# A change to a kernel

A Trainium2 kernel in Tile. Each change is traced through the code before it is run; then its result is given, and at the end why.

## The inputs

From the reference program:

~~~python
D_MODEL = 1024
BATCH = 1
SEQ = 512
DEPTH = 2
HEAD_DIM = 64
GRID_W = 64
NA_HEADS = D_MODEL // (4 * HEAD_DIM)
NA_WIN_H = 8
NA_WIN_W = 16
MLA_HEADS = 3 * D_MODEL // (8 * HEAD_DIM)
MLA_Q_LORA = D_MODEL // 4
MLA_KV_LORA = D_MODEL // 8
MLA_NOPE = 64
MLA_ROPE = 32
MLA_V = 64
MLA_BLOCK = 128
SWA_HEADS = 3 * D_MODEL // (8 * HEAD_DIM)
SWA_KV_HEADS = 2
SWA_WINDOW = 128
SWA_BLOCK = 128
ROPE_THETA = 10000.0
N_EXPERTS = 16
EC_CAPACITY = 2
D_EXPERT = D_MODEL
RMS_EPS = 1e-6
NEG_INF = -1e30
A_W = NA_HEADS * HEAD_DIM
B_W = MLA_HEADS * MLA_V
C_W = SWA_HEADS * HEAD_DIM
D_MIX = A_W + B_W + C_W
IN_WIDTHS = (A_W, A_W, A_W,
             MLA_Q_LORA, MLA_KV_LORA, MLA_ROPE,
             SWA_HEADS * HEAD_DIM, SWA_KV_HEADS * HEAD_DIM, SWA_KV_HEADS * HEAD_DIM)
IN_COLS = sum(IN_WIDTHS)
IN_OFFSETS = tuple(int(v) for v in np.cumsum(IN_WIDTHS)[:-1])
kernel_name = 'hybrid_na_mla_swa_ec_encoder'
_drawn_inputs = setup_inputs
def setup_inputs(seed: int = 0) -> dict:
    key = jax.random.key(seed)
    ks = jax.random.split(key, 17)
    f32 = jnp.float32
    def nrm(k, shape, scale):
        return jax.random.normal(k, shape, f32) * scale
    def gain(k, shape):
        return 1.0 + 0.05 * jax.random.normal(k, shape, f32)
    return {
        'x': nrm(ks[0], (BATCH, SEQ, D_MODEL), 1.0),
        'attn_norm': gain(ks[1], (DEPTH, D_MODEL)),
        'w_in': nrm(ks[2], (DEPTH, D_MODEL, IN_COLS), D_MODEL ** -0.5),
        'na_rpb': nrm(ks[3], (DEPTH, NA_HEADS, 2 * NA_WIN_H - 1, 2 * NA_WIN_W - 1), 0.1),
        'mla_q_norm': gain(ks[4], (DEPTH, MLA_Q_LORA)),
        'mla_w_uq': nrm(ks[5], (DEPTH, MLA_Q_LORA, MLA_HEADS * (MLA_NOPE + MLA_ROPE)), MLA_Q_LORA ** -0.5),
        'mla_kv_norm': gain(ks[6], (DEPTH, MLA_KV_LORA)),
        'mla_w_ukv': nrm(ks[7], (DEPTH, MLA_KV_LORA, MLA_HEADS * (MLA_NOPE + MLA_V)), MLA_KV_LORA ** -0.5),
        'swa_sink': nrm(ks[8], (DEPTH, SWA_HEADS), 1.0),
        'group_norm': gain(ks[9], (DEPTH, D_MIX)),
        'w_out': nrm(ks[10], (DEPTH, D_MIX, D_MODEL), D_MIX ** -0.5),
        'ffn_norm': gain(ks[11], (DEPTH, D_MODEL)),
        'w_router': nrm(ks[12], (DEPTH, D_MODEL, N_EXPERTS), D_MODEL ** -0.5),
        'w_gate': nrm(ks[13], (DEPTH, N_EXPERTS, D_MODEL, D_EXPERT), D_MODEL ** -0.5),
        'w_up': nrm(ks[14], (DEPTH, N_EXPERTS, D_MODEL, D_EXPERT), D_MODEL ** -0.5),
        'w_down': nrm(ks[15], (DEPTH, N_EXPERTS, D_EXPERT, D_MODEL), D_EXPERT ** -0.5),
        'final_norm': gain(ks[16], (D_MODEL,)),
    }
def setup_inputs(seed=0):
    import zlib
    import numpy as np
    out = dict(_drawn_inputs(seed))
    spreads = {}
    factors = {'swa_sink': 8.0}
    for name, (base, spread) in spreads.items():
        noise = np.random.default_rng([zlib.crc32(name.encode()), seed]).standard_normal(out[name].shape)
        drawn = base * np.exp(spread * noise) if base else spread * noise
        out[name] = __import__('jax').numpy.asarray(drawn.astype(out[name].dtype))
    for name, factor in factors.items():
        out[name] = (out[name] * factor).astype(out[name].dtype)
    return out
~~~

## The kernel

This version passes the check below. Parts that the changes do not touch are left out, as marked.

~~~python
from contextlib import ExitStack
from types import SimpleNamespace
import numpy as np
import concourse.bass as bass
import concourse.tile as tile
from concourse import mybir
F32 = mybir.dt.float32
F32R = mybir.dt.float32r
BF16 = mybir.dt.bfloat16
AF = mybir.ActivationFunctionType
ALU = mybir.AluOpType
AX = mybir.AxisListType
P = 128
D = 1024
S = 512
NT = S // P
KD = D // P
DEPTH = 2
NEXP = 16
# ... lines 20 to 46 left out
PSB = [2, 1, 1]
KN = {'wol': 0, 'wob': 0, 'woa': 0, 'oa0': 1, 'oan': 2, 'oc': 7, 'gl': 2, 'op': 0, 'fp': 0, 'hp': 8, 'sk': 0, 'tail': 5, 'p0': 0, 'm0': 0, 'm1': 3, 'm2': 0, 'm3': 0, 'l1': 0, 't1': 1, 'ms': [4, 2, 2], 'fv': 0, 'ov': 0, 'b1': 4, 'st': [1, 1, 2, 2, 2], 'pin': 1, 'lp': 0, 'qt': 1, 'qp': 1, 'd0': 0, 'd1': 0, 'd2': 0, 'd3': 0, 'd4': 3, 'd5': 2, 'd6': 3}
EVS = {'inC': [4, 1], 'NA': [5, 3], 'up': [2, 1], 'MLA': [3, 2]}
def build(tc, x, w_in, w_uq, w_ukv, w_out, w_gate, w_up, w_down, pv, wr, cst, nab, fin, out):
    nc = tc.nc
    ctx = ExitStack()
    with ctx:
        const = ctx.enter_context(tc.tile_pool(name="const", bufs=1))
        bpool = ctx.enter_context(tc.tile_pool(name="big", bufs=NB_B))
        spool = ctx.enter_context(tc.tile_pool(name="sm", bufs=1))
# ... lines 57 to 62 left out
        def big(s, dt=F32):
            return bpool.tile([P, 2048], dt, name=nm(s), tag="b")
        CUT = {"cp0": (0, 0, 512, 1), "cp1": (0, 512, 512, 1), "cp2": (0, 1024, 512, 1), "kpn": (0, 1536, 128, 1),
# ... lines 66 to 70 left out
        OWN = {"sb": 2, "PT": 2, "qn": 1, "kn": 1}
        TY, TY0 = 3, NMIX + 320
        cut, turn, tys = [], dict.fromkeys([*CUT, *OWN], 0), {}
        def recut(n):
            cut[:] = [big("cut", F32R if i == 0 else F32) for i in range(n)]
        def sm(s, dt=F32, n=512):
            i, o, w, m = CUT.get(s, (0, 0, 0, 0)) if cut else (0, 0, 0, 0)
            own = OWN.get(s, 0)
            j = turn[s] % (m + own)
            turn[s] += 1
            if j < own:
                return spool.tile([P, 512], dt, name=nm(s), tag=s, bufs=own)
            o += (j - own) * w
            t = cut[i][:, o:o + (n if dt != BF16 else n // 2)]
            return t.bitcast(dt) if dt == BF16 else t
# ... lines 86 to 91 left out
        p_in, p_s, p_t, p_q, p_o = bank("in", 2), bank("S", 2), bank("tr", PSB[0]), bank("trq", 1) if PSB[1] else None, bank("o", PSB[2])
# ... lines 93 to 108 left out
        def hd(ap, n):
            return ap.rearrange("p (h d) -> p h d", h=n)
        def act(o, i, scale=None):
            if scale is None:
                nc.scalar.activation(o, i, AF.Copy)
            else:
                nc.scalar.activation(o, i, AF.Copy, scale=scale)
# ... lines 116 to 119 left out
        def sub(eng, o, i, hi):
            eng.tensor_tensor(o, i, hi.bitcast(F32), op=ALU.subtract)
        def T32(o, i):
            nc.tensor.transpose(o, i, ident)
        def TR(o, i):
            nc.tensor.transpose(o, i, ident_r)
# ... lines 126 to 221 left out
        def pv_unit(o, b, kbs, scores, v_of, softmax):
            PTs = []
            nk = len(kbs) * P
            for a in range(2):
                sp = p_s()
                scores(sp[:, :nk], a, b, kbs)
                sb = sm("sb")
                softmax(sb[:, :nk], sp[:, :nk], a, b)
                pt = p_t()
                for i in range(len(kbs)):
                    T32(pt[:, i * P:(i + 1) * P], sb[:, i * P:(i + 1) * P])
                PT = sm("PT")
                evac(PT[:, :nk], pt[:, :nk])
                PTs.append(PT)
# ... lines 236 to 239 left out
        def group_ssq(sq, acc, first):
            pq = p_t()
# ... lines 242 to 245 left out
            else:
                nc.vector.tensor_tensor(acc, acc, pq[:, :NT], op=ALU.add)
        tq_n = [0]
        def p_tq(dt=F32):
            tq_n[0] += 1
            return p_q(dt) if tq_n[0] % 3 == 0 else p_t(dt)
        BAND = [list(range(max(0, b - 1), min(4, b + 2))) for b in range(NT)]
        def split(raw, wh, wl, eng=None):
            pool_scale(wh, raw)
            sub(eng or nc.vector, wl, raw, wh)
        def open_layer(L):
            self = SimpleNamespace()
            w, hT = {}, {}
            def load(j):
                raw = big("wraw")[:, :1536].rearrange("p (k n) -> p k n", n=384)
                nc.sync.dma_start(raw, w_in[L, j * 512:(j + 1) * 512, 1184:1568].rearrange("(k p) n -> p k n", p=P))
                w[j] = raw, *(big(n, F32R)[:, :1536].rearrange("p (k n) -> p k n", n=384) for n in ("wh", "wl"))
            def transposes(j, bank=p_t):
                tiles = [big("hT", F32R) for _ in range(2)]
                hT[j] = [x.rearrange("p (k t) -> p k t", k=4) for x in tiles]
                for k in range(j * 4, j * 4 + 4):
                    pt = bank()
                    for t in range(NT):
                        T32(pt[:, t * P:(t + 1) * P], h[j][:, t, k % 4 * P:(k % 4 + 1) * P])
# ... lines 270 to 282 left out
            def proj(o, wt, t, k):
                ts = slice(t * P, (t + 1) * P)
                mm3(o, self.hi(k)[:, ts], self.lo(k)[:, ts], *wt, k == 0, k == KD - 1)
# ... lines 286 to 289 left out
        for L in range(DEPTH):
# ... lines 291 to 293 left out
            def load_in(c0, n, L=L):
                raw = big("wraw")[:, :KD * n].rearrange("p (k n) -> p k n", n=n)
                nc.sync.dma_start(raw, w_in[L, :, c0:c0 + n].rearrange("(k p) n -> p k n", p=P))
                wh = big("wh", F32R)
                wl = wh[:, 1024:] if n <= 128 else big("wl", F32R)
                wh = wh[:, :KD * n].rearrange("p (k n) -> p k n", n=n)
                wl = wl[:, :KD * n].rearrange("p (k n) -> p k n", n=n)
                for j in range(2):
                    ks = slice(j * 4, j * 4 + 4)
# ... lines 303 to 316 left out
            nc.sync.dma_start(cut[3][:, :NMIX - NWR], cst[:, NRES:C_TRI])
            nc.sync.dma_start(cut[3][:, NMIX - NWR:NMIX], wr[L])
            swm = cut[3][:, C_SWM - NRES:C_SWM - NRES + 384]
            ropeC, ropeS, mlaC, mlaS = (cut[3][:, o - NRES:o - NRES + NT * d].rearrange("p (t d) -> p t d", d=d)
                                        for o, d in ((C_RC, 64), (C_RS, 64), (C_MC, 32), (C_MS, 32)))
            first.transposes(1, p_t if L == 0 or not KN["t1"] else p_ti)
# ... lines 323 to 327 left out
            for n in range(2):
                for t in range(NT):
                    junk = sm("jk", BF16)
# ... lines 331 to 333 left out
            nc.vector.tensor_tensor(ssq, ssq2[:, :NT], ssq2[:, NT:], op=ALU.add)
            r1 = rstd(ssq, NT, 1.0 / D, "n1")
            r8 = ty("r8", NT)
            nc.vector.tensor_scalar(r8, r1, 0.125, None, op0=ALU.mult)
            MR = big("MR", F32R)
            chl = []
            def latent_units():
                def load():
                    st["wB"] = []
                    for j in range(2):
                        raw = big("wraw")[:, :1664].rearrange("p (k n) -> p k n", n=416)
                        nc.sync.dma_start(raw, w_in[L, j * 512:(j + 1) * 512, 768:1184]
                                          .rearrange("(k p) n -> p k n", p=P))
                        w = [big(n, F32R)[:, :1664].rearrange("p (k n) -> p k n", n=416) for n in ("wh", "wl")]
                        for i in range(2):
                            ks = slice(i * 2, i * 2 + 2)
                            split(raw[:, ks], w[0][:, ks], w[1][:, ks])
                        st["wB"].append(w)
                def tile_(t):
                    if t == 0:
                        st["ssm"] = ty("ssm", 2 * NT)
                        cpb = big("cp")
                        st["cp"] = [cpb[:, i * 512:(i + 1) * 512] for i in range(NT)]
                    o = p_in()
                    for k in range(KD):
# ... lines 359 to 361 left out
                    nc.vector.tensor_scalar(cp[:, :416], o[:, :416], r1[:, t:t + 1], None, op0=ALU.mult)
                    jk = sm("jk", BF16)
# ... lines 364 to 366 left out
                def parts(i):
                    if i == 0:
                        st["MF"] = MF = big("MF")
                        st["cparts"] = [MR[:, 1536:2048], MR[:, 0:512], MR[:, 512:1024]]
                        st["cparts"] += [sm(f"cp{j}", F32R) for j in range(3)]
                    pt = p_t()
                    for t in range(NT):
                        T32(pt[:, t * P:(t + 1) * P], st["cp"][t][:, i * P:(i + 1) * P])
# ... lines 375 to 378 left out
                    chl.append((ch, cl))
                def key_rope(t):
                    kp = sm("kp", n=32)
                    rope(kp.unsqueeze(1), st["cp"][t][:, 384:416].unsqueeze(1), mlaC[:, t], mlaS[:, t], 1, 16)
                    kpn = sm("kpn", F32R, n=P).rearrange("p (j i d) -> p i j d", j=2, i=2)
                    kp2 = kp.unsqueeze(1).to_broadcast([P, 2, 32])
                    act(kpn[:, 0], kp2)
                    sub(nc.vector, kpn[:, 1], kp2, kpn[:, 0])
                    pt = p_q(F32R)
                    TR(pt[:, :P], kpn.rearrange("p i j d -> p j i d"))
                    nc.vector.tensor_copy(kR[:, t * P:(t + 1) * P], pt[:, :P].bitcast(F32))
                def stats():
                    ssm = st["ssm"]
                    sv = ty("mv", 2 * NT)
                    nc.vector.tensor_scalar(sv[:, :NT], ssm[:, :NT], 1.0 / 256, EPS, op0=ALU.mult, op1=ALU.add)
                    nc.vector.tensor_scalar(sv[:, NT:], ssm[:, NT:], 1.0 / 128, EPS, op0=ALU.mult, op1=ALU.add)
                    st["r2"] = rsqrt(sv, 2 * NT, "m")
                    st["rq"] = ty("mrq", NT)
                    nc.vector.tensor_scalar(st["rq"], st["r2"][:, :NT], -MLA_SCALE, None, op0=ALU.mult)
                return ([load], [lambda t=t: tile_(t) for t in range(NT)],
                        [lambda i=i: parts(i) for i in range(3)] + [lambda t=t: key_rope(t) for t in range(NT)]
                        + [stats])
            kR = MR[:, 1024:1536]
            def swap(o, i):
                for a in range(2):
                    nc.gpsimd.dma_start(o[a * 64:(a + 1) * 64], i[(1 - a) * 64:(2 - a) * 64])
            def mv_(kb, c0, n):
                return st["MF"][:, kb * 384 + c0:kb * 384 + c0 + n]
            def load_up(L=L):
                ur = big("uraw")
                uh, ul = big("uh", F32R), big("ul", F32R)
                nc.sync.dma_start(ur[:, :1152].rearrange("p (k n) -> p k n", n=576),
                                  w_uq[L].rearrange("(k p) n -> p k n", p=P))
                nc.sync.dma_start(ur[:, 1152:1920], w_ukv[L])
                split(ur[:, :1920], uh[:, :1920], ul[:, :1920])
                return uh, ul
            def up_unit(t):
                if t == 0:
                    ma, mb, mc = (big("mq", F32R) for _ in range(3))
# ... lines 418 to 424 stand in the diff
                r2, rq = st["r2"], st["rq"]
                nat = st["un"][t % 2]
                qn, qrn = hd(nat[:, :768], 6), hd(nat[:, 768:1536], 6)
                w = sm("w")
                qf = hd(w[:, :192], 6)
                rkv = r2[:, NT + t:NT + t + 1]
                kns = []
                for g in range(2):
                    hs = slice(g * 3, g * 3 + 3)
                    o = p_in()
                    for i in range(2):
                        cs = slice(i * 576 + g * 288, i * 576 + g * 288 + 288)
                        mm3(o[:, :288], chl[i][0][:, ts], chl[i][1][:, ts], uh[:, cs], ul[:, cs], i == 0, i == 1)
                    ov = hd(o[:, :288], 3)
                    act(qn[:, hs, 0:64], ov[:, :, 0:64], rq[:, t:t + 1])
                    act(qf[:, hs], ov[:, :, 64:96], rq[:, t:t + 1])
                    scaled_sub(qn[:, hs, 64:128], ov[:, :, 0:64], rq[:, t:t + 1], qn[:, hs, 0:64])
                    o = p_in()
                    cs = slice(1152 + g * 384, 1152 + g * 384 + 384)
                    mm3(o[:, :384], chl[2][0][:, ts], chl[2][1][:, ts], uh[:, cs], ul[:, cs], True, True)
                    okv = hd(o[:, :384], 3)
                    kn = hd(sm(("kn", "qn", "k3")[(2 * t + g) % 3], F32R, n=384)[:, :384], 3)
                    act(kn[:, :, 0:64], okv[:, :, 0:64], rkv)
                    scaled_sub(kn[:, :, 64:128], okv[:, :, 0:64], rkv, kn[:, :, 0:64])
                    act(hd(mv_(t, g * 192, 192), 3), okv[:, :, 64:128], rkv)
                    kns.append(kn)
                qr = hd(w[:, 256:448], 6)
                rope(qr, qf, mlaC[:, t], mlaS[:, t], 6, 16)
                qv = qrn.rearrange("p h (i d) -> p h i d", i=4)
                qr2 = qr.unsqueeze(2).to_broadcast([P, 6, 2, 32])
                act(qv[:, :, 0:4:3], qr2)
                sub(nc.vector, qv[:, :, 1:3], qr2, qv[:, :, 0:4:3])
                for g, hs in enumerate((range(4), range(4, 6))):
                    pt = p_tq(F32R)[:, :len(hs) * P]
                    for a, hh in enumerate(hs):
                        TR(pt[:, a * P:(a + 1) * P], qn[:, hh])
                    evac(mq[g][0][:, :, ts], hd(pt.bitcast(F32), len(hs)))
                    if t != 1 and t != 2:
                        tt = slice(0, P) if t == 0 else slice(P, S)
                        swap(mq[g][1][:, :, tt], mq[g][0][:, :, tt])
                for p in range(3):
                    pt = p_tq(F32R)
                    for a in range(2):
                        hh = p * 2 + a
                        TR(pt[:, a * P:(a + 1) * P], qrn[:, hh])
                        TR(pt[:, (2 + a) * P:(3 + a) * P], kns[hh // 3][:, hh % 3])
                    evac(mk[p][:, :, :, ts], pt.bitcast(F32).rearrange("p (j h t) -> p j h t", j=2, h=2))
# ... lines 472 to 475 left out
            def out_parts(o, gch, oh, ol, order=None):
                src = o if order is None else order(o)
                g = vec(V_GN, gch)
                ot = sm("ot")
                sq = sm("sq")
                ov, qv = (ot, sq) if order is None else (ot.rearrange("p (r c) -> p r c", r=8),
# ... lines 482 to 484 left out
                pool_scale(oh, ot)
                sub(nc.vector, ol, ot, oh)
                return sq
            ssg = [ty("ssg", NT, bufs=3) for _ in range(3)]
            def mla_unit(pair, b):
                if pair == 0:
                    st["oB"] = p_o()
                def scores(sp, a, b, kbs):
                    bs = slice(b * P, (b + 1) * P)
                    mq, mk = st["mq"][pair // 2], st["mk"]
                    hh = pair % 2 * 2 + a
                    nc.tensor.matmul(sp, mq[0][:, hh, bs], mk[pair][:, 1, a], start=True, stop=False)
                    nc.tensor.matmul(sp, mq[1][:, hh, bs], mk[pair][:, 1, a], start=False, stop=False)
                    nc.tensor.matmul(sp, mk[pair][:, 0, a, bs], kR, start=False, stop=True)
# ... lines 499 to 506 left out
            def mla_fin(b):
                o = st["oB"][:, :384]
                if KN["fv"]:
                    sq = sm("sq")
                    nc.scalar.activation(sq[:, :384], o, AF.Square)
                    oh, ol = sm("qn", F32R)[:, :384], sm("kn", F32R)[:, :384]
                    nc.vector.tensor_tensor(hd(oh, 3), hd(o, 3),
                                            V[:, V_GN + 2:V_GN + 5].unsqueeze(2).to_broadcast([P, 3, P]), op=ALU.mult)
                    for i in range(3):
                        cs = slice(i * P, (i + 1) * P)
                        scaled_sub(ol[:, cs], o[:, cs], vec(V_GN, 2 + i), oh[:, cs])
                else:
                    ot = sm("ot")[:, :384]
                    nc.vector.tensor_tensor(hd(ot, 3), hd(o, 3),
                                            V[:, V_GN + 2:V_GN + 5].unsqueeze(2).to_broadcast([P, 3, P]), op=ALU.mult)
                    sq = sm("sq")
                    nc.scalar.activation(sq[:, :384], o, AF.Square)
                    oh, ol = sm("qn", F32R)[:, :384], sm("kn", F32R)[:, :384]
                    pool_scale(oh, ot)
                    sub(nc.vector, ol, ot, oh)
# ... lines 527 to 531 left out
                return hd(oh, 3), hd(ol, 3), rstd(pq[:, :1], 1, 1.0 / 384, "gB")
            def fin_part(i):
                if i == 0:
                    st["fl"] = sm("qn", F32R), sm("kn", F32R), sm("sq")
                    st["oL"] = [p_in(), p_in()]
                cs = slice(i * P, (i + 1) * P)
                oh, ol, sq = (x[:, cs] for x in st["fl"])
                o = st["oB"][:, cs]
                act(oh, o, vec(V_GN, 2 + i))
                nc.scalar.activation(sq, o, AF.Square)
                scaled_sub(ol, o, vec(V_GN, 2 + i), oh)
                for half in range(2):
                    hs = slice(half * 512, (half + 1) * 512)
                    mm3(st["oL"][half], oh, ol, woB[0][i][:, hs], woB[1][i][:, hs], i == 0, i == 2)
                if i == 2:
# ... lines 547 to 550 left out
                    for half in range(2):
                        hh = h[half][:, NT - 1]
                        nc.vector.scalar_tensor_tensor(hh, st["oL"][half], rg, hh, op0=ALU.mult, op1=ALU.add)
            def swa_proj_units():
                def q(t):
                    if t == 0:
                        st["sq03"] = hd(big("sq03", F32R), 4)
                        st["sqk"] = hd(big("sqk", F32R), 4)
                    ts = slice(t * P, (t + 1) * P)
                    if t % 2 == 0:
                        st["qn"], st["qf"] = big("qn", F32R), big("qf")
                    qn = hd(st["qn"][:, t % 2 * 768:t % 2 * 768 + 768], 6)
                    qf, qr = (hd(st["qf"][:, o:o + 384], 6) for o in (t % 2 * 768, t % 2 * 768 + 384))
                    act(qf, hd(oQ[t][:, :384], 6), r8[:, t:t + 1])
                    rope(qr, qf, ropeC[:, t], ropeS[:, t], 6, 32, st["qf"][:, 1536:1920], nc.vector)
                    act(qn[:, :, 0:64], qr)
                    sub(nc.vector, qn[:, :, 64:128], qr, qn[:, :, 0:64])
                    pt = p_tq(F32R)
                    for a in range(4):
                        TR(pt[:, a * P:(a + 1) * P], qn[:, a])
                    evac(st["sq03"][:, :, ts], hd(pt.bitcast(F32), 4))
                    pt = p_tq(F32R)
                    for a in range(2):
                        TR(pt[:, a * P:(a + 1) * P], qn[:, 4 + a])
                    evac(st["sqk"][:, 0:2, ts], hd(pt[:, :256].bitcast(F32), 2))
                def kv(t):
                    if t == 0:
                        st["skb"] = hd(MR[:, :1024], 2)
                        st["vc"] = sm("vc").rearrange("p (t n) -> p t n", t=4)
                    ts = slice(t * P, (t + 1) * P)
                    o = p_in()
                    for k in range(KD):
                        proj(o[:, :256], (st["wc"][0][:, k], st["wc"][1][:, k]), t, k)
                    w = sm("w")
                    kf = hd(w[:, :128], 2)
                    act(kf, hd(o[:, :128], 2), r1[:, t:t + 1])
                    act(st["vc"][:, t], o[:, 128:256], r1[:, t:t + 1])
                    kr = hd(w[:, 128:256], 2)
                    rope(kr, kf, ropeC[:, t], ropeS[:, t], 2, 32)
                    kn = hd(sm("kn", F32R), 4)
                    act(kn[:, 0:2, 0:64], kr)
                    sub(nc.vector, kn[:, 0:2, 64:128], kr, kn[:, 0:2, 0:64])
# ... lines 593 to 596 left out
                    for a in range(2 if KN["sk"] else 4):
                        TR(pt[:, a * P:(a + 1) * P], kn[:, a])
                    evac(st["sqk"][:, 2:4, ts], hd(pt[:, :256].bitcast(F32), 2))
                    if KN["sk"] == 0:
                        evac(st["skb"][:, :, ts], hd(pt[:, 256:].bitcast(F32), 2))
                    elif KN["sk"] == 1 or t % 2:
                        ts = slice(t * P if KN["sk"] == 1 else (t - 1) * P, (t + 1) * P)
                        swap(st["skb"][:, :, ts], st["sqk"][:, 2:4, ts])
                return [lambda t=t: q(t) for t in range(NT)], [lambda t=t: kv(t) for t in range(NT)]
            def swa_units():
                units = []
                nsink = ty("nsink", NSH)
                nc.vector.tensor_scalar(nsink, V[:, V_SINK:V_SINK + NSH], -1.0, None, op0=ALU.mult)
                for pair in range(3):
                    o_ = [None]
                    def scores(sp, a, b, kbs, pair=pair):
                        bs = slice(b * P, (b + 1) * P)
                        ks = slice(kbs[0] * P, (kbs[-1] + 1) * P)
                        hh = pair * 2 + a
                        q = st["sq03"][:, hh, bs] if hh < 4 else st["sqk"][:, hh - 4, bs]
                        nc.tensor.matmul(sp, q, st["sqk"][:, 2 + hh // 3, ks], start=True, stop=False)
                        nc.tensor.matmul(sp, q, st["skb"][:, hh // 3, ks], start=False, stop=True)
                    def softmax(sb, sp, a, b, pair=pair, nsink=nsink):
                        hh = pair * 2 + a
                        m0 = P if b == 0 else 0
                        negm = ty("negm", 1, bufs=5)
                        nc.vector.tensor_tensor_reduce(sb, sp, swm[:, m0:m0 + sb.shape[1]], scale=-1.0,
                                                       scalar=nsink[:, hh:hh + 1], op0=ALU.add, op1=ALU.min,
# ... lines 625 to 718 left out
            def na_units():
                units = []
                NAV = [(0, 256), (256, 384), (256, 384), (640, 256)]
                for pair in range(2):
# ... lines 723 to 728 left out
                    def softmax(sb, sp, a, b, pair=pair):
                        v0, n = NAV[b]
                        negm = ty("negm", 1, bufs=5)
                        nc.vector.tensor_tensor_reduce(sb, sp, st["bias"][:, a, v0:v0 + n], scale=-1.0, scalar=BIG,
                                                       op0=ALU.add, op1=ALU.min, accum_out=negm)
# ... lines 734 to 736 left out
                    for b in range(NT):
                        def unit(b=b, pair=pair, o_=o_, scores=scores, softmax=softmax):
                            if b == 0:
                                st["bias"] = big("nab")[:, :1792].rearrange("p (h n) -> p h n", h=2)
# ... lines 741 to 743 left out
                                if pair == 0:
                                    oA = big("oA", F32R).rearrange("p (j c t) -> p j c t", j=2, c=2)
# ... lines 746 to 752 left out
                        units.append(unit)
                return units
            def load_out(ch0, n, L=L):
                hs, ls = [], []
                for j in range(0, n, 2):
                    m = min(2, n - j)
                    raw = big("woraw")[:, :m * D].rearrange("p (k n) -> p k n", n=D)
                    nc.sync.dma_start(raw, w_out[L, (ch0 + j) * P:(ch0 + j + m) * P, :]
                                      .rearrange("(k p) n -> p k n", p=P))
                    if m == 2:
                        wh = big("woh", F32R)[:, :m * D].rearrange("p (k n) -> p k n", n=D)
                        wl = big("wol", F32R)[:, :m * D].rearrange("p (k n) -> p k n", n=D)
                    else:
                        both = big("wohl", F32R).rearrange("p (k n) -> p k n", n=D)
                        wh, wl = both[:, 0:1], both[:, 1:2]
                    for i in range(m):
                        if KN["wol"] > 2:
                            w_ = 1024 // KN["wol"]
                            for q in range(KN["wol"]):
                                cs = slice(q * w_, q * w_ + w_)
                                split(raw[:, i, cs], wh[:, i, cs], wl[:, i, cs])
                        elif KN["wol"]:
                            for q in range(2):
                                cs = slice(q * 512, q * 512 + 512)
                                split(raw[:, i, cs], wh[:, i, cs], wl[:, i, cs], nc.gpsimd if KN["wol"] == 1 or q else None)
                        else:
                            split(raw[:, i], wh[:, i], wl[:, i])
                        hs.append(wh[:, i])
                        ls.append(wl[:, i])
                return hs, ls
            def outproj(t, half, oh, ol, wo, rg):
# ... lines 784 to 786 left out
                cs = slice(half * 512, (half + 1) * 512)
                if not KN["ov"]:
                    for i in range(n):
                        mm3(o, oh[:, i], ol[:, i], hs[i][:, cs], ls[i][:, cs], i == 0, i == n - 1)
                    nc.vector.scalar_tensor_tensor(h[half][:, t], o, rg, h[half][:, t], op0=ALU.mult, op1=ALU.add)
                    return
                for i in range(n):
                    nc.tensor.matmul(o, oh[:, i], hs[i][:, cs], start=(i == 0), stop=False)
                    nc.tensor.matmul(o, oh[:, i], ls[i][:, cs], start=False, stop=False)
                for i in range(n):
                    nc.tensor.matmul(o, ol[:, i], hs[i][:, cs], start=False, stop=(i == n - 1))
                nc.vector.scalar_tensor_tensor(h[half][:, t], o, rg, h[half][:, t], op0=ALU.mult, op1=ALU.add)
            def out_units(key, n, ch0, g):
# ... lines 800 to 802 left out
                def unit(t, half):
                    ts = slice(t * P, (t + 1) * P)
# ... lines 805 to 807 left out
            def spread(a, b):
                r = []
                merge([lambda u=u: r.append(u) for u in a], [lambda u=u: r.append(u) for u in b])
# ... lines 811 to 831 left out
            gw = cut[3][:, NMIX - NWR:NMIX].rearrange("p (k e) -> p k e", e=NEXP)
            nc.vector.tensor_tensor(gw, gw, V[:, V_FFN:V_FFN + KD].unsqueeze(2).to_broadcast([P, KD, NEXP]), op=ALU.mult)
            affr = ty("aff", NT * (NEXP + 1)).rearrange("p (t e) -> p t e", e=NEXP + 1)
            aff = affr[:, :, :NEXP]
            def router(t):
                ss = ty("ss2", 2)
                for n in range(2):
                    junk = sm("jk", BF16)
                    nc.scalar.activation(junk, h[n][:, t], AF.Square, accum_out=ss[:, n:n + 1])
                sv = ty("ssv", 1)
                nc.vector.tensor_tensor(sv, ss[:, 0:1], ss[:, 1:2], op=ALU.add)
                r = rstd(sv, 1, 1.0 / D, "n2")
                nc.gpsimd.tensor_copy(affr[:, t, NEXP:], r)
                xT = []
                for half in range(2):
                    pt = p_t()
                    for k in range(4):
                        T32(pt[:, k * P:(k + 1) * P], h[half][:, t, k * P:(k + 1) * P])
                    s = sm("w")
                    act(s, pt)
                    xT.append(s)
# ... lines 853 to 855 left out
                for k in range(KD):
                    nc.tensor.matmul(pl[:, :NEXP], xT[k // 4][:, (k % 4) * P:(k % 4 + 1) * P], gw[:, k],
                                     start=(k == 0), stop=(k == KD - 1))
# ... lines 859 to 861 left out
                nc.vector.tensor_reduce(mx, pl[:, :NEXP], axis=AX.X, op=ALU.max)
                nmx = ty("nmx", 1)
                nc.vector.tensor_scalar(nmx, mx, r, -1.0, op0=ALU.mult, op1=ALU.mult)
                ex = ty("ex", NEXP, bufs=1)
                l = ty("rl16", 1)
                nc.scalar.activation(ex, pl[:, :NEXP], AF.Exp, bias=nmx, scale=r, accum_out=l)
                rl = ty("rrl", 1)
                nc.vector.reciprocal(rl, l)
                nc.vector.tensor_scalar(aff[:, t], ex, rl, None, op0=ALU.mult)
                pa = p_q()
                T32(pa[:NEXP, :P], aff[:, t])
                if t != 1:
                    st["wk"], st["wn"] = (sm("va"), 0) if t == 0 else (st["cand"], CAP)
                wk, wn = st["wk"], st["wn"]
                nc.vector.tensor_copy(wk[:NEXP, wn:wn + P], pa[:NEXP, :P])
                st["wn"] += P
            def top(t):
                wk, wn = st["wk"], st["wn"]
                st["cand"] = cand = sm("va")
                for i in range(CAP // 8):
                    nc.vector.max(cand[:NEXP, i * 8:(i + 1) * 8], wk[:NEXP, :wn])
                    if t == NT - 1:
                        busy(KN["d5"], cand[:NEXP, i * 8:(i + 1) * 8])
                    if i < CAP // 8 - 1:
                        nc.vector.match_replace(wk[:NEXP, :wn], cand[:NEXP, i * 8:(i + 1) * 8], wk[:NEXP, :wn], -1.0)
# ... lines 887 to 911 left out
                        outproj(b - 1, pair, *fin_[:2], woB, fin_[2])
                        if pair == 1:
                            router(b - 1)
                    elif b > 1:
                        top(b - 1)
                    if b == NT - 1 and KN["lp"] and pair:
                        if pair == 1:
                            fin_part(0)
                            fin_part(1)
                        else:
                            with tc.high_priority(offset=KN["lp"]):
                                fin_part(2)
                if b < NT - 1 or not KN["lp"]:
                    fin_ = mla_fin(b)
            if not KN["lp"]:
                for half in range(2):
# ... lines 928 to 933 stand in the diff
            dg = ty("dg", NEXP)
            nc.vector.tensor_scalar(dg[:NEXP, :], ident[:NEXP, :NEXP], cand[:NEXP, CAP - 1:CAP], None, op0=ALU.mult)
            pth = p_t()
            nc.tensor.matmul(pth[:, :NEXP], ones[:NEXP, :], dg[:NEXP, :], start=True, stop=True)
            ge = ty("ge", 2 * NT * NEXP, BF16).rearrange("p (t j e) -> p t j e", t=NT, j=2)
            thb = pth[:, :NEXP].unsqueeze(1).to_broadcast([P, NT, NEXP])
            nc.vector.tensor_tensor(ge[:, :, 0], aff, thb, op=ALU.is_gt)
            nc.vector.tensor_tensor(ge[:, :, 1], aff, thb, op=ALU.is_equal)
            pc = p_q()
            pcv = pc[:, :2 * NT * NEXP].rearrange("p (t j e) -> p t j e", t=NT, j=2)
            nc.tensor.matmul(pc[:, :2 * NT * NEXP], tri_b, ge, start=True, stop=False)
            for u in range(NT - 1):
                n = NT - 1 - u
                nc.tensor.matmul(pcv[:, u + 1:], ones_b, ge[:, u:u + 1].to_broadcast([P, n, 2, NEXP]), start=False, stop=False)
            for u in range(NT):
                nc.tensor.matmul(pcv[:, :, 1], ones_b, ge[:, u:u + 1, 0].to_broadcast([P, NT, NEXP]), start=False,
                                 stop=(u == NT - 1))
            busy(KN["d6"])
            if WARM[3]:
                o = p_s()
                for _ in range(WARM[3]):
                    nc.tensor.matmul(o[:, :2 * NT * NEXP], tri_b, ge, start=True, stop=True)
            pos = ty("pos", NT * NEXP).rearrange("p (t e) -> p t e", e=NEXP)
            ps2 = ty("pos2", 2 * NT * NEXP).rearrange("p (t j e) -> p t j e", t=NT, j=2)
            nc.vector.tensor_tensor(ps2, pcv, ge, op=ALU.mult)
            nc.vector.tensor_tensor(pos, ps2[:, :, 0], ps2[:, :, 1], op=ALU.add)
            def weights(w_, e, k0, n, cs=slice(D)):
                ws = []
                for a in range(2):
                    wt = big("ew")[:, :n * (cs.stop - (cs.start or 0))].rearrange("p (k n) -> p k n", k=n)
                    nc.sync.dma_start(wt, w_[L, e + a, k0 * P:(k0 + n) * P, cs]
                                      .rearrange("(k p) n -> p k n", p=P))
                    ws.append(wt)
                return k0, n, ws
            def both(w_, e, k):
                wt = big("ew").rearrange("p (a k n) -> p a k n", a=2, k=1)
                for a in range(2):
                    nc.sync.dma_start(wt[:, a, 0], w_[L, e + a, k * P:(k + 1) * P])
                return k, 1, [wt[:, 0], wt[:, 1]]
# ... lines 973 to 978 stand in the diff
                k0, m, ws = piece
                for k in range(k0, k0 + m):
                    for n in range(len(o)):
                        for a in range(2):
                            i = nc.tensor.matmul(o[n][a * 64:(a + 1) * 64, :],
                                             src[k // 4][:, k % 4, a * 64:(a + 1) * 64],
                                             ws[a][:, k - k0, n * 512:n * 512 + o[n].shape[1]],
# ... lines 986 to 1018 stand in the diff
                    k = piece[0] + piece[1]
                    gather_to(k)
                    if pin and done < len(steps):
                        gather_to(k0s[done] + 1)
# ... lines 1023 to 1029 stand in the diff
                nc.vector.tensor_copy(rsl, pA[:, NEXP:NEXP + 1])
                sg = []
                for n in range(2):
                    s = sm("sb")
                    nc.scalar.activation(s, og[n], AF.Silu, scale=rsl)
# ... lines 1035 to 1040 stand in the diff
                    ahead()
                    i = len(late)
                    if i % 4 == 0:
                        st["G"] = big("G", F32R)
                    if i % 2 == 0:
# ... lines 1046 to 1065 stand in the diff
                yh, yl = sm("sb", F32R)[:, :w], sm("sb", F32R)[:, :w]
                act(yh, oy, asl)
                scaled_sub(yl, oy, asl, yh)
                for t in range(NT):
# ... lines 1070 to 1076 stand in the diff
                oys = [p_in(), p_in()]
                for k in range(0, KD, 2):
                    expert_mm(oys, hT, down_w[k // 2] if down_w else weights(w_down, e, k, 2))
# ... lines 1080 to 1088 stand in the diff
                ks = [sum(ms[:i]) for i in range(len(ms))]
                return [weights(w_down, e, k0, m, slice(n * 512, (n + 1) * 512)) for k0, m in zip(ks, ms)]
            def half(n, ws, G, asl, hT, banks=None, cs=slice(0, 512)):
                oy = p_in()[:, :cs.stop - cs.start]
                for piece in ws:
                    expert_mm([oy], hT, piece)
                combine(n, oy, G, asl, banks, cs)
            gate_w = ()
            for e in range(NEXP - 2 * tail, NEXP, 2):
                nxt = {}
                def ahead(e=e, nxt=nxt):
                    nxt["down"] = down_half(e, 0, (4, 4))
                    nxt["gate"] = [weights(w_gate, e + 2, k, 2) for k in range(0, KD, 2)]
                if e < NEXP - 2:
                    p = hidden(e, gate_w, (), ahead)
                    gate_w = nxt["gate"]
                else:
                    p = hidden(e, gate_w)
                    if L + 1 < DEPTH:
                        first = open_layer(L + 1)
                        first.load(0)
                        if KN["l1"]:
                            first.load(1)
                    nxt["down"] = down_half(e, 0, (4, 4))
                late.append((e, p))
                half(0, nxt["down"], *p) if e < NEXP - 2 else None
            cuts = [slice(0, 256), slice(256, 512)] if KN["qt"] > 1 or KN["qt"] and L == DEPTH - 1 else [slice(0, 512)]
            def second(i):
                e = late[i][0]
                if e < NEXP - 2:
                    return down_half(e, 1, (4, 4))
                ws = []
                for cs in cuts:
                    ms = KN["ms"] if cs.stop == 512 else [4, 4] if KN["qp"] else [8]
                    ks = [sum(ms[:i]) for i in range(len(ms))]
                    ws.append([weights(w_down, e, k0, m, slice(512 + cs.start, 512 + cs.stop)) for k0, m in zip(ks, ms)])
# ... lines 1125 to 1131 stand in the diff
                    first.products(0)
            LB = (p_t, p_t, p_t, p_in) if L + 1 < DEPTH else (p_t, p_q, p_o, p_t)
            for i, (e, p) in enumerate(late):
                if i + 2 < tail:
                    ws.append(second(i + 2))
                if e < NEXP - 2:
                    half(1, ws[i], *p)
# ... lines 1139 to 1145 stand in the diff
        nc.sync.dma_start(fg, fin)
        os = [big("fo").rearrange("p (t d) -> p t d", t=2) for _ in range(2)]
        ssq3 = ty("ssq3", 3 * NT).rearrange("p (j t) -> p j t", j=3)
        def square(t, j, hh):
            junk = sm("PT").bitcast(BF16)[:, :hh.shape[1]]
            nc.scalar.activation(junk, hh, AF.Square, accum_out=ssq3[:, j, t:t + 1])
        for t in range(NT):
            square(t, 0, h[0][:, t])
            nc.gpsimd.tensor_tensor(os[t // 2][:, t % 2, :512], h[0][:, t], fg[:, :512], op=ALU.mult)
        for t in range(NT):
            square(t, 1, h[1][:, t, :256])
        most = ty("most", NT)
        nc.vector.tensor_tensor(most, ssq3[:, 0], ssq3[:, 1], op=ALU.add)
        nc.vector.tensor_scalar(most, most, 1.0 / D, EPS, op0=ALU.mult, op1=ALU.add)
        for t in range(NT):
            square(t, 2, h[1][:, t, 256:])
            sv = ty("ssv", 1)
            nc.vector.scalar_tensor_tensor(sv, ssq3[:, 2, t:t + 1], 1.0 / D, most[:, t:t + 1], op0=ALU.mult, op1=ALU.add)
# ... lines 1164 to 1166 left out
            nc.vector.scalar_tensor_tensor(o[:, 512:], h[1][:, t], r, fg[:, 512:], op0=ALU.mult, op1=ALU.mult)
# ... lines 1168 to 1189 left out
def _na_bias(rpb):
    r, cl = np.arange(P) % 8, np.arange(P) // 8
    tiles = []
    for b, kbs in ((0, (0, 1)), (1, (0, 1, 2)), (3, (2, 3))):
        qc = b * 16 + cl
        kc = np.concatenate([kb * 16 + cl for kb in kbs])
        kr = np.concatenate([r for _ in kbs])
# ... lines 1197 to 1201 left out
        tiles.append(np.where(ok[None, None], g, np.float32(NEG)).astype(rpb.dtype))
# ... lines 1203 to 1216 left out
def _arrays(inp):
    inp = {k: np.asarray(v) for k, v in inp.items()}
    return {
# ... lines 1220 to 1228 left out
        "wr": inp["w_router"].reshape(DEPTH, KD, P, NEXP).transpose(0, 2, 1, 3).reshape(DEPTH, P, NWR),
# ... lines 1230 to 1233 left out
def kernel(**inputs):
# ... lines 1235 to 1238 left out
    for name, a in _arrays(inputs).items():
        a = np.ascontiguousarray(a)
        arrays[f"in_{name}_dram"] = a
        args.append(nc.dram_tensor(f"in_{name}_dram", a.shape, mybir.dt.from_np(a.dtype), kind="ExternalInput").ap())
    args.append(nc.dram_tensor("out_0_dram", (S, D), F32, kind="ExternalOutput").ap())
# ... lines 1244 to 1247 left out
~~~

## The check

Each version is built for the chip and then run in the instruction-level simulator with its race detector on. The run must end, and the outputs must be finite and agree with the reference within bounds. A version can fail by a data race, a semaphore race, a deadlock, NaN or inf, wrong values, a read of memory that it has not written, or a refusal by the build. The simulator fills memory that was never written with NaN and refuses most reads of bytes that still belong to an earlier tile. Tile gives a tile its slot at its first write; tiles of one tag take their slots in the order in which the code first writes them, while other ready work may be reordered; a deadlock over slots is found when the kernel is built. The race detector takes semaphore waits and drains, with what follows from them, as order. Queue order serves between TensorE's matmuls and transposes, except in the row-tile case below; on another engine it does not order a compute instruction's write after an earlier compute instruction's read, whatever the distance. It also counts as data races, when nothing orders them, two engines on one PSUM bank and 32-partition quadrant, reads included; two matmuls from different row tiles of one tiling mode into one bank and quadrant; and two Pool instructions in which different Q7 cores both read or both write the same 16 partitions, the cores being counted from each operand's start partition. A wait on an engine's compute instruction covers its earlier compute instructions. Most reads of SBUF or PSUM bytes last written under another tensor's name are refused, padding included.

## Change 1, to the kernel above

~~~diff
--- before.py
+++ after.py
@@ -418,7 +418,8 @@
                     mb = mb.rearrange("p (j h t) -> p j h t", j=2, h=2)
                     st["mq"] = [(hd(ma, 4), hd(mc, 4)), (mb[:, 0], mb[:, 1])]
                     st["un"] = [big("un", F32R) for _ in range(2)]
-                    st["mk"] = [big("mk", F32R).rearrange("p (j h t) -> p j h t", j=2, h=2) for _ in range(3)]
+                    st["mkr"] = [big("mk", F32R) for _ in range(3)]
+                    st["mk"] = [x.rearrange("p (j h t) -> p j h t", j=2, h=2) for x in st["mkr"]]
                 uh, ul = st["u"]
                 mq, mk = st["mq"], st["mk"]
                 ts = slice(t * P, (t + 1) * P)
@@ -928,6 +929,12 @@
                     outproj(NT - 1, half, *fin_[:2], woB, fin_[2])
             busy(KN["d1"])
             router(NT - 1)
+            parts = [x.rearrange("p (t d) -> p t d", t=NT) for x in (*st["mkr"], MR)]
+            hh, hl = parts[:2], parts[2:]
+            for j in range(2):
+                for t in range(NT):
+                    act(hh[j][:, t], h[j][:, t])
+                    sub(nc.gpsimd, hl[j][:, t], h[j][:, t], hh[j][:, t])
             busy(KN["d4"])
             top(NT - 1)
             cand = st["cand"]
@@ -973,6 +980,7 @@
             gate0 = [both(w_gate, 0, k) for k in range(KN["b1"])]
             gate0 += [weights(w_gate, 0, k, 2) for k in range(KN["b1"], KD, 2)]
             up0, down0 = ([weights(w_, 0, k, 2) for k in range(0, KD, 2)] for w_ in (w_up, w_down))
+            oh_tile, xs_tile = cut[0], cut[2]
             recut(0)
             tail, late = KN["tail"], []
             def expert_mm(o, src, piece, pin=False):
@@ -986,33 +994,42 @@
                                                  start=(k == 0), stop=(k == KD - 1), skip_group_check=True)
                             if pin:
                                 tc.keep_in_program_order(i)
-            def hidden(e, gate_w=(), up_w=(), ahead=None):
-                oh = sm("qn").rearrange("p (t s) -> p t s", t=NT)
-                for a in range(2):
+            ohs = hd(oh_tile, 2)
+            xs_ = xs_tile.rearrange("p (i k s) -> p i k s", i=2, k=KD)
+            def places(r):
+                oh = ohs[:, r % 2].rearrange("p (t s) -> p t s", t=NT)
+                for a in range(4):
                     nc.vector.tensor_tensor(oh[:, :, a * 64:(a + 1) * 64],
                                             iota.unsqueeze(1).to_broadcast([P, NT, 64]),
-                                            pos[:, :, e + a].unsqueeze(2).to_broadcast([P, NT, 64]), op=ALU.is_equal)
-                xs = []
-                def gather(k0, n):
-                    pg = p_t()[:, :n * P].rearrange("p (k s) -> p k s", k=n)
-                    for k in range(n):
-                        for t in range(NT):
-                            nc.tensor.matmul(pg[:, k], h[k0 // 4][:, t, (k0 % 4 + k) * P:(k0 % 4 + k + 1) * P],
-                                             oh[:, t], start=(t == 0), stop=(t == NT - 1))
-                    if k0 % 4 == 0:
-                        xs.append(sm("PT").rearrange("p (k s) -> p k s", k=4))
-                    nc.vector.tensor_tensor(xs[k0 // 4][:, k0 % 4:k0 % 4 + n], pg,
+                                            pos[:, :, r * 4 + a].unsqueeze(2).to_broadcast([P, NT, 64]), op=ALU.is_equal)
+                return oh
+            def gather(oh, k0, n):
+                pg = p_t()[:, :n * 256].rearrange("p (k s) -> p k s", k=n)
+                for k in range(n):
+                    cs = slice((k0 % 4 + k) * P, (k0 % 4 + k + 1) * P)
+                    for t in range(NT):
+                        for x in (hh, hl):
+                            nc.tensor.matmul(pg[:, k], x[k0 // 4][:, t, cs], oh[:, t],
+                                             start=(t == 0 and x is hh), stop=(t == NT - 1 and x is hl))
+                for i in range(2):
+                    nc.vector.tensor_tensor(xs_[:, i, k0:k0 + n], pg[:, :, i * P:(i + 1) * P],
                                             V[:, V_FFN + k0:V_FFN + k0 + n].unsqueeze(2).to_broadcast([P, n, P]),
                                             op=ALU.mult)
+            oh_ = [places(0)]
+            def hidden(e, gate_w=(), up_w=(), ahead=None):
+                r, i2 = e // 4, e // 2 % 2
+                oh4 = oh_[r]
+                oh = oh4[:, :, i2 * P:(i2 + 1) * P]
+                xs = [xs_[:, i2, j * 4:j * 4 + 4] for j in range(2)]
                 og, ou = [p_in(), p_in()], [p_s(), p_s()]
                 pin = KN["pin"] and e == 0
-                steps = KN["st"] if e == 0 else [4, 4]
+                steps = KN["st"] if e == 0 else []
                 k0s = [sum(steps[:i]) for i in range(len(steps))]
                 done = 0
                 def gather_to(k):
                     nonlocal done
                     while done < len(steps) and k0s[done] < k:
-                        gather(k0s[done], steps[done])
+                        gather(oh4, k0s[done], steps[done])
                         done += 1
                 for i in range(len(gate_w) or KD // 2):
                     piece = gate_w[i] if gate_w else weights(w_gate, e, i * 2, 2)
@@ -1023,7 +1040,7 @@
                     expert_mm(og, xs, piece, pin)
                 pA = p_q()
                 for t in range(NT):
-                    nc.tensor.matmul(pA[:, :NEXP + 1], oh[:, t], affr[:, t], start=(t == 0), stop=(t == NT - 1))
+                    nc.tensor.matmul(pA[:, :NEXP + 1], oh[:, t].bitcast(F32), affr[:, t], start=(t == 0), stop=(t == NT - 1))
                 asl, rsl = ty("ask", 1, bufs=tail) if ahead else ty("asl", 1), ty("rsl", 1)
                 for a in range(2):
                     nc.vector.tensor_copy(asl[a * 64:(a + 1) * 64, :], pA[a * 64:(a + 1) * 64, e + a:e + a + 1])
@@ -1035,6 +1052,9 @@
                     sg.append(s)
                 if e == NEXP - 2:
                     log_exp_tables()
+                more = i2 == 1 and e < NEXP - 2
+                if more:
+                    oh_.append(places(r + 1))
                 for k in range(0, KD, 2):
                     expert_mm(ou, xs, up_w[k // 2] if up_w else weights(w_up, e, k, 2), pin)
                 if ahead:
@@ -1046,20 +1066,26 @@
                         st["hk"] = big("hk")
                     keptG = st["G"][:, i % 4 * 512:i % 4 * 512 + 512]
                     kept = st["hk"][:, i % 2 * 1024:i % 2 * 1024 + 1024]
-                pG = p_t()
+                pG = p_t(F32R)
                 for t in range(NT):
-                    T32(pG[:, t * P:(t + 1) * P], oh[:, t])
+                    TR(pG[:, t * P:(t + 1) * P], oh[:, t])
                 G = keptG if ahead else sm("kn", F32R)
-                nc.vector.tensor_copy(G, pG)
+                nc.vector.tensor_copy(G, pG.bitcast(F32))
+                for n in range(2):
+                    nc.vector.scalar_tensor_tensor(sg[n], ou[n], rsl, sg[n], op0=ALU.mult, op1=ALU.mult)
+                if more:
+                    for k in range(0, 6, 2):
+                        gather(oh_[r + 1], k, 2)
                 hT = []
                 for n in range(2):
-                    nc.vector.scalar_tensor_tensor(sg[n], ou[n], rsl, sg[n], op0=ALU.mult, op1=ALU.mult)
                     pt = p_t()
                     for k in range(4):
                         T32(pt[:, k * P:(k + 1) * P], sg[n][:, k * P:(k + 1) * P])
                     s = kept[:, n * 512:(n + 1) * 512] if ahead else sm("PT")
                     nc.scalar.activation(s, pt, AF.Copy)
                     hT.append(s.rearrange("p (k s) -> p k s", k=4))
+                if more:
+                    gather(oh_[r + 1], 6, 2)
                 return G, asl, hT
             def combine(n, oy, G, asl, banks=None, cs=slice(0, 512)):
                 w = cs.stop - cs.start
@@ -1070,7 +1096,7 @@
                     o = (banks or [p_t] * NT)[t]()[:, :w]
                     nc.tensor.matmul(o, G[:, t * P:(t + 1) * P], yh, start=True, stop=False)
                     nc.tensor.matmul(o, G[:, t * P:(t + 1) * P], yl, start=False, stop=True)
-                    nc.vector.tensor_tensor(hn[n][:, t, cs], hn[n][:, t, cs], o, op=ALU.add)
+                    nc.vector.tensor_tensor(h[n][:, t, cs], h[n][:, t, cs], o, op=ALU.add)
             gate_w, down_w = gate0, down0
             for e in range(0, NEXP - 2 * tail, 2):
                 G, asl, hT = hidden(e, gate_w, up0 if e == 0 else ())
@@ -1080,9 +1106,6 @@
                 gate_w, down_w = (), ()
                 if e == 0:
                     gate_w = [weights(w_gate, 2, k, 2) for k in range(0, KD, 2)]
-                    hn = [big("h").rearrange("p (t d) -> p t d", t=NT) for _ in range(2)]
-                    act(hn[0], h[0])
-                    nc.vector.tensor_copy(hn[1], h[1])
                 for n in range(2):
                     combine(n, oys[n], G, asl)
             def down_half(e, n, ms):
@@ -1125,7 +1148,6 @@
                 return ws
             ws = [second(i) for i in range(min(2, tail))]
             half(0, nxt["down"], *p)
-            h[0] = hn[0]
             if L + 1 < DEPTH:
                 first.transposes(0, p_s)
                 if KN["p0"] == 1:
@@ -1139,7 +1161,6 @@
                 else:
                     for cs, pieces in zip(cuts, ws[i]):
                         half(1, pieces, *p, LB, cs)
-            h[1] = hn[1]
             if L + 1 < DEPTH and KN["p0"] == 0:
                 first.products(0)
         fg = big("fg")[:, :D]
~~~

### Trace

1. Hunks in order.
- `up_unit`: the three `big("mk", F32R)` tiles are also kept raw in `st["mkr"]`. Tag "b", 8 KiB per partition each.
- After `router(NT - 1)`: `mkr[0..2]` and `MR` are viewed as [P, 4, 512]. ACT writes `hh` and Pool writes `hl`.
- Before `recut(0)`: `cut[0]` and `cut[2]` are kept as `oh_tile` and `xs_tile`.
- `hidden`: `places` and `gather` move out. They now work on four experts, 256 columns, F32R, with `xs_` in one shared tile.
- `pA`: `oh` is bitcast to F32.
- `more`: the next round's places and gathers run inside the odd pair of a round.
- `pG`: now an F32R transpose. The `sg` products move ahead of the transposes.
- `combine`: adds into `h`. The `hn` tiles, their copies and the two rebindings go.

2. First hunk. `st["mk"]` is built from the same three tiles in the same order, so the `evac(mk[p]...)` writes and the score reads are unaltered. Closed.

3. Is everything in `mkr` and `MR` finished when it is overwritten? `kR = MR[:, 1024:1536]` and `mk[pair]` are read by the MLA `scores`. `skb` in `MR[:, :1024]` is read by the sliding-window scores. The last MLA output is consumed by `outproj(NT - 1, half, ...)`, printed before the new block, and `router(NT - 1)` follows it. The writes go to the same tiles under the same names, so Tile tracks write-after-read on them. Each j,t pair writes 512 columns and t runs 0..3, so all 2048 columns of each tile are written before a gather reads them.

4. Are the new writes legal and right? `act(hh[j][:, t], h[j][:, t])` is an SBUF copy rounded to F32R. `sub(nc.gpsimd, ...)` reads `h` and `hi.bitcast(F32)` in SBUF and writes SBUF. The Trainium skill's page on PSUM bars Pool only from PSUM, and no operand is there. Every operand starts at partition 0, so each Q7 core keeps its own 16 partitions. `parts[:2]` is `mkr[0], mkr[1]`; `parts[2:]` is `mkr[2], MR`; two halves of the model width each. `h` is complete, since `outproj` for the last block has been traced. High plus low part restores nearly the whole fp32 value, so one-hot gathering keeps its accuracy.

5. `places(0)`: `hd(oh_tile, 2)` gives [P, 2, 1024]; with t=4, s is 256. The loop over a = 0..3 fills columns 0..255 with experts 4r..4r+3, using `pos[:, :, r*4+a]`. For r=3, a=3 the index is 15, the last expert. All 1024 columns are written. `cut[0]` is F32R by `recut`, so the comparison writes an F32R tile, and 0 and 1 are exact. Any earlier slices of `cut[0]` belong to the same tile, so their readers are ordered.

6. `gather`: for e=0 the steps are [1,1,2,2,2], k0s 0,1,2,4,6. n=1 uses 256 fp32 columns, and n=2 uses 512, exactly one bank. The old `[4, 4]` would give 1024, but it is replaced by `[]`. At k0=2, `cs` is 256..384, then 384..512; at k0=6 the list index is 1 with the same columns. Does the start of `pg[:, 1]` damage `pg[:, 0]`? It clears bits over the bank, not data, and group 0 has had its stop by then, as the Trainium skill's page "PSUM — Partial Sum Buffer" states for first-matmul flags. `x is hh` compares list objects, so start is true once (t=0, high) and stop once (t=3, low).

7. `xs_` is [P, 2, 8, 128] = 2048 elements. The multiply reads one PSUM input `pg[:, :, i*P:(i+1)*P]` and an SBUF broadcast, both [P, n, 128]. Each gather fills both i. For e=0, gate pieces end at k=1,2,3,4,6,8, so `gather_to` covers all five steps before the last piece is used. For e=2, `xs_[:, 1]` has been filled by e=0's gathers.

8. Next rounds: `more` holds at e=2, 6, 10. `places(1)` writes `ohs[:, 1]` while `ohs[:, 0]` is in use. `places(2)` at e=6 overwrites half 0, whose last readers are the `pA` and `pG` of e=2. `gather(oh_[r+1], k, 2)` for k=0,2,4 and then 6 comes after all `ou` matmuls, the last reads of `xs_`. The overwrites are later in program order and tracked. e=4 then finds `oh_[1]` and all eight chunks; e=12 finds `oh_[3]`. At e=14 `more` is false, so no index 16 arises.

9. `pA` takes an F32 bitcast of 0/1 with `affr` in F32, so operand types agree. Its 128 columns are the two experts of this e, and rows a*64 match `e + a`. `TR` writes `p_t(F32R)` as `p_tq(F32R)` does by calling `p_t(dt)`. The transpose output and input share a dtype, and `pG.bitcast(F32)` feeds the copy to F32R `G`.

10. PSUM slots: `pG` is drained by the copy to `G`; each `pg` is drained by two multiplies; the `pt` tiles follow. With two "tr" banks each use waits only for an earlier drain on VectorE or ScalarE. The multiplies wait only for `ou` readers already in the queue, so no cycle is seen. Among the expert matmuls, pinned ones exist only at e=0, whose gathers precede their consumers.

11. `combine` now adds into `h`. Do any later gathers see the altered `h`? They read `hh` and `hl`, written once before. The router is done, and `affr`, `pos` are separate. Removing `h[0] = hn[0]` leaves `first.transposes(0, p_s)` reading `h[0]` after every half-0 combine; `h[1]` likewise. The values agree.

12. Small slots: `sm` after `recut(0)` may use only OWN names. "PT" serves hT alone, "sb" serves sg then yh/yl, and "kn" serves G; demand falls. The `sg` products move earlier but still follow `ou`.

13. Slots of tag "b" are the open risk. In the tail `ahead()` first writes 4 down tiles and 8 gate tiles, before `G` and `hk`. At e=10 the new `hk` therefore needs, at once: h 2, mkr 3, MR 1, oh 1, xs 1, ew 12, G 1, hk 2 = 23. `TY = 3` suggests that `ty` slices before `recut(0)`, such as `affr` and `pos`, sit in `cut[3]`, which makes 24. The old peak was 20 by the same count (h 2, hn 2, cut 1, ew 12, G 1, hk 2). If `NB_B` were below the need, `hk` could not be placed, the down tiles could not be released, and the build would find a deadlock.

14. `NB_B` stands in omitted lines. SBUF leaves about 208 KiB per partition by the Trainium skill's page on SBUF. The own `sm` tiles take 6 × 2 KiB = 12 KiB, so 24 tiles take 192 KiB and leave about 4 KiB for constants and small tiles. Placing small tiles inside `cut[3]` is what such a tight layout needs; with 23 tiles about 8 KiB more would be free. So 24 is plausible, though not shown.

15. Other phases: at e=12 `mkr` and `MR` are free, giving h 2, cut 1, oh 1, xs 1, ew 12, G 1, hk 2 = 20. At e=14 `G` and `hk` are already placed before `first.load(0)`, and the missing `hn` eases the count. At e=0 the weight tiles stream with no tag-b tile written behind them that they need.

16. Weighing: indices, types, order and values close. The remaining doubt is the 23 or 24 live big tiles at e=10, a deadlock if the pool is smaller. The riskiest new access, the rewriting of `xs_` for the next round, is closed by `expert_mm(ou, xs, ...)` standing before `gather(oh_[r + 1], k, 2)`. The forecast is a pass, with deadlock as the main alternative.

Verdict before the run: it passes the check (chance of passing: 69 in 100).

### Result

The version passed the check. It also gave the right result on a Trainium2 chip.

## Why change 1 passed

A near version deadlocked:

~~~text
DeadlockException: Deadlock detected!
Tile ew_488_3308 (needed by I-3309, InstDMACopy from kernel.py::969) is waiting for a slot of tag 'b' of pool 'big' (bufs=24); all of that tag's slots are held by ew_470_3268, ew_471_3271, ew_472_3274, ew_473_3277, ew_474_3280, ew_475_3282, ew_476_3284, ew_477_3286, ew_478_3288, ew_479_3290, ew_480_3292, ew_481_3294, ew_482_3296, ew_483_3298, ew_484_3300, ew_485_3302, ew_486_3304, ew_487_3306, h_1_70, h_2_71, hh_453_3176, hh_454_3177, hl_455_3178, hl_456_3179.
If the tiles on a line above must be live at the same time, raise bufs= for their tag or give some of them another tag.
[cut]
~~~

From that version to this one:

~~~diff
--- before.py
+++ after.py
@@ -419,5 +419,6 @@
                     st["mq"] = [(hd(ma, 4), hd(mc, 4)), (mb[:, 0], mb[:, 1])]
                     st["un"] = [big("un", F32R) for _ in range(2)]
-                    st["mk"] = [big("mk", F32R).rearrange("p (j h t) -> p j h t", j=2, h=2) for _ in range(3)]
+                    st["mkr"] = [big("mk", F32R) for _ in range(3)]
+                    st["mk"] = [x.rearrange("p (j h t) -> p j h t", j=2, h=2) for x in st["mkr"]]
                 uh, ul = st["u"]
                 mq, mk = st["mq"], st["mk"]
@@ -929,5 +930,6 @@
             busy(KN["d1"])
             router(NT - 1)
-            hh, hl = ([big(n, F32R).rearrange("p (t d) -> p t d", t=NT) for _ in range(2)] for n in ("hh", "hl"))
+            parts = [x.rearrange("p (t d) -> p t d", t=NT) for x in (*st["mkr"], MR)]
+            hh, hl = parts[:2], parts[2:]
             for j in range(2):
                 for t in range(NT):
@@ -979,4 +981,5 @@
             gate0 += [weights(w_gate, 0, k, 2) for k in range(KN["b1"], KD, 2)]
             up0, down0 = ([weights(w_, 0, k, 2) for k in range(0, KD, 2)] for w_ in (w_up, w_down))
+            oh_tile, xs_tile = cut[0], cut[2]
             recut(0)
             tail, late = KN["tail"], []
@@ -992,6 +995,6 @@
                             if pin:
                                 tc.keep_in_program_order(i)
-            ohs = hd(big("oh", F32R), 2)
-            xs_ = big("xs").rearrange("p (i k s) -> p i k s", i=2, k=KD)
+            ohs = hd(oh_tile, 2)
+            xs_ = xs_tile.rearrange("p (i k s) -> p i k s", i=2, k=KD)
             def places(r):
                 oh = ohs[:, r % 2].rearrange("p (t s) -> p t s", t=NT)
~~~

The place most likely to break was the weight prefetch in front of expert 0. Tile gives slots of one tag in the order of first writes (a stated rule of the builder; the message shows the resulting wait). `gate0`, `up0` and `down0` write 8 + 8 + 8 = 24 `ew` tiles.

In the near version `big("oh", F32R)` and `big("xs")` come after those writes. The message lists 18 `ew` (8 gate, 8 up, 2 down), 2 `h`, 2 `hh` and 2 `hl`: all 24 slots. `ew_488`, the third down tile, waits. No gate tile can be freed, because its matmuls need `xs`, which needs `oh`, and both first writes queue behind the remaining down tiles. That chain is read from the code; the message names only the waiter and the holders.

`oh_tile, xs_tile = cut[0], cut[2]` keeps it right: both already own slots. Now 2 `h`, 3 `mkr`, `MR` and 2 cut tiles take 8, leaving 16 for gate and up. Gathers run, the gate matmuls release their tiles, and `down0` follows. Taking `hh`/`hl` from `mkr` and `MR` leaves that part at four tiles; alone it would still leave `oh` and `xs` behind the weights (not run).

The trace in hindsight. The forecast was right. Step 15 decided it, in one line: at e=0 no tag-b tile is "written behind them that they need". Step 13 looked for the deadlock at e=10 instead.

Step 12 is false: "PT" serves "hT alone". `square` also takes `sm("PT")` after the layers.

Steps 13 and 14 rested on the left-out `NB_B` and on a guess that small slices sit in `cut[3]`. The message gives bufs=24. It lists no cut tile although `pos` was still unread, so likely `cut[3]` was not held: 2+3+1+1+1+12+1+2 = 23, which fits.

To carry over. When a change adds tiles to a tag whose weights are prefetched, check whether the first consumer of those weights needs a tile of that tag first written after them; if the prefetch alone can fill the remaining slots, the build deadlocks.
